# A change to a kernel

A Trainium2 kernel in raw Bass. Each change is traced through the code before it is run; then its result is given, and at the end why.

## The inputs

From the reference program:

~~~python
D_MODEL = 2048
BATCH = 1
SEQ = 256
DEPTH = 2
PLE_DIM = 256
D_A = D_MODEL // 2
A_GROUPS = 8
CONV_A_WIDTH = 31
D_B = D_MODEL // 2
RG_HEADS = 8
RG_HEAD_DIM = D_B // RG_HEADS
CONV_B_WIDTH = 4
RG_C = 8.0
SB_HEADS = 16
SB_HEAD_DIM = D_MODEL // SB_HEADS
BLOCK_Q = 128
D_FF = 4 * D_MODEL
N_EVEN = (DEPTH + 1) // 2
N_ODD = DEPTH // 2
EPS = 1e-6
D_IN_REC = 2 * D_A + 2 * D_B
kernel_name = "hybrid_conformer_rglru_stickbreaking_trunk"
_drawn_inputs = setup_inputs
def setup_inputs(seed: int = 0) -> dict:
    key = jax.random.key(seed)
    ks = jax.random.split(key, 32)
    f32 = jnp.float32
    nrm = lambda k, shape, fan_in: jax.random.normal(k, shape, f32) * (fan_in ** -0.5)
    gain = lambda k, shape: 1.0 + 0.05 * jax.random.normal(k, shape, f32)
    small = lambda k, shape: 0.02 * jax.random.normal(k, shape, f32)
    a_c = jax.random.uniform(ks[16], (N_EVEN, D_B), f32, 0.9, 0.999)
    a0 = a_c ** (1.0 / RG_C)
    rg_lambda = jnp.log(a0) - jnp.log1p(-a0)
    return {
        "x": jax.random.normal(ks[0], (BATCH, SEQ, D_MODEL), f32),
        "p": jax.random.normal(ks[1], (DEPTH, BATCH, SEQ, PLE_DIM), f32),
        "norm_mix_g": gain(ks[2], (DEPTH, D_MODEL)),
        "norm_mlp_g": gain(ks[3], (DEPTH, D_MODEL)),
        "norm_ple_g": gain(ks[4], (DEPTH, D_MODEL)),
        "norm_f_g": gain(ks[5], (D_MODEL,)),
        "w_in_rec": nrm(ks[6], (N_EVEN, D_MODEL, D_IN_REC), D_MODEL),
        "conv_a_w": nrm(ks[7], (N_EVEN, CONV_A_WIDTH, D_A), CONV_A_WIDTH),
        "conv_a_b": small(ks[8], (N_EVEN, D_A)),
        "ln_a_g": gain(ks[9], (N_EVEN, D_A)),
        "ln_a_b": small(ks[10], (N_EVEN, D_A)),
        "conv_b_w": nrm(ks[11], (N_EVEN, CONV_B_WIDTH, D_B), CONV_B_WIDTH),
        "conv_b_b": small(ks[12], (N_EVEN, D_B)),
        "w_rg_a": nrm(ks[13], (N_EVEN, RG_HEADS, RG_HEAD_DIM, RG_HEAD_DIM), RG_HEAD_DIM),
        "b_rg_a": small(ks[14], (N_EVEN, D_B)),
        "w_rg_x": nrm(ks[15], (N_EVEN, RG_HEADS, RG_HEAD_DIM, RG_HEAD_DIM), RG_HEAD_DIM),
        "b_rg_x": small(ks[17], (N_EVEN, D_B)),
        "rg_lambda": rg_lambda,
        "w_out_rec": nrm(ks[18], (N_EVEN, D_A + D_B, D_MODEL), D_A + D_B),
        "w_qkv": nrm(ks[19], (N_ODD, D_MODEL, 3 * D_MODEL), D_MODEL),
        "w_o_attn": nrm(ks[20], (N_ODD, D_MODEL, D_MODEL), D_MODEL),
        "w_mlp_up": nrm(ks[21], (DEPTH, D_MODEL, D_FF), D_MODEL),
        "w_mlp_down": nrm(ks[22], (DEPTH, D_FF, D_MODEL), D_FF),
        "w_ple_proj": nrm(ks[23], (DEPTH, PLE_DIM, D_MODEL), PLE_DIM),
        "w_ple_gate": nrm(ks[24], (DEPTH, D_MODEL, D_MODEL), D_MODEL),
    }
def setup_inputs(seed=0):
    import zlib
    import numpy as np
    out = dict(_drawn_inputs(seed))
    spreads = {}
    factors = {'norm_ple_g': 7.326, 'conv_a_b': 3.157, 'ln_a_b': 6.832, 'b_rg_a': 52.824, 'b_rg_x': 29.04}
    for name, (base, spread) in spreads.items():
        noise = np.random.default_rng([zlib.crc32(name.encode()), seed]).standard_normal(out[name].shape)
        drawn = base * np.exp(spread * noise) if base else spread * noise
        out[name] = __import__('jax').numpy.asarray(drawn.astype(out[name].dtype))
    for name, factor in factors.items():
        out[name] = (out[name] * factor).astype(out[name].dtype)
    return out
~~~

## The kernel

This version passes the check below. Parts that the changes do not touch are left out, as marked.

~~~python
from contextlib import ExitStack
import concourse.bass as bass
from concourse import mybir
P = 128
D = 2048
T = 256
DA = D // 2
DB = D // 2
CA = 31
CB = 4
DH = 128
NT = D // P
NG = D // T
NRAW = 4
NSPL = 8
EPS = 1e-6
PAD_A = CA - 1
PAD_B = CB - 1
XRP = PAD_B + T + 1
ALU = mybir.AluOpType
ACT = mybir.ActivationFunctionType
F32 = mybir.dt.float32
F32R = mybir.dt.float32r
AX_X = mybir.AxisListType.X
G_REC, C_REC = 0, 2
C_RG = 16
G_GLU, C_GLU = 8, 34
G_OUTB, C_OUTB = 16, 66
G_PLE0, C_PLE0 = 24, 82
G_OUTA, C_OUTA = 32, 87
G_MLP0, C_MLP0 = 40, 103
G_GATE0, C_GATE0 = 104, 359
G_QKV, C_QKV = 112, 391
G_PLE1, C_PLE1 = 136, 487
G_OUT1, C_OUT1 = 144, 492
G_MLP1, C_MLP1 = 152, 524
G_GATE1, C_GATE1 = 216, 780
# ... lines 38 to 50 stand in the diff
def pool_adds(pair, k):
    return pair * (TAPS_POOL - 1) + max(k, 1)
LAM_STEPS = 17
OUT_PIECES = ((0, 2), (2, 6), (6, 11), (11, 16))
SUMMED = tuple(k for k in range(C_GLU + 17, C_PLE0, 2) if (k - C_GLU - 17) % 8 < 6)
def cuts(m):
    return m - sum(1 for k in SUMMED if k < m)
def sums(m):
    return sum(1 for k in SUMMED if k < m and k % NSPL == m % NSPL)
GAIN = 0
CONV_A_W = GAIN + 7 * NT
CONV_A_B = CONV_A_W + 8 * CA
LN_G = CONV_A_B + 8
LN_B = LN_G + 8
CONV_B_W = LN_B + 8
CONV_B_B = CONV_B_W + 8 * CB
RG_BA = CONV_B_B + 8
RG_BX = RG_BA + 8
LAMBDA = RG_BX + 8
NPAR = LAMBDA + 8
def trunk(nc, xT, pT, par, w_in, w_rg_a, w_rg_x, w_out, w_qkv, w_o, w_up, w_down, w_proj, w_gate, outT):
    with ExitStack() as ctx:
        def sb(name, shape, dt=F32):
            return ctx.enter_context(nc.sbuf_tensor(name, shape, dt))
        def sem(name):
            return ctx.enter_context(nc.semaphore(name))
        raw = sb("raw", [P, NRAW, 4, 256])
        spl = sb("spl", [P, NSPL, 4, 2, 256], F32R)
        h = sb("h", [P, NT, T])
        cross = sb("cross", [P, 2, T])
        tv = sb("tv", [P, 2, T])
        nacc = sb("nacc", [P, T])
        rB = sb("rB", [P, T])
# ... lines 84 to 94 left out
        XA = sb("XA", [P, NT, 2, T], F32R)
        with nc.sbuf_tensor("glu", [P, 8, PAD_A + T], F32) as glu, \
                nc.sbuf_tensor("xrp", [P, 2, XRP], F32) as xrp, \
                nc.sbuf_tensor("rest", [P, 8 * 2 * T - 8 * (PAD_A + T) - 2 * XRP], F32) as rest, \
                nc.sbuf_tensor("rg", [P, 8, 2, T], F32) as rg:
            prod = rest[:, 0:NPROD * T].rearrange("p (k n) -> p k n", k=NPROD)
        XB = sb("XB", [P, NT, 2, T], F32R)
        with nc.sbuf_tensor("qk0", [P, 2, 2, 2, T], F32R) as qk0, nc.sbuf_tensor("v0", [P, 2, 2, T], F32R) as v0, \
                nc.sbuf_tensor("te", [P, 2, 384], F32) as te:
            pass
        pp = sb("pp", [P, NT, T])
        with nc.sbuf_tensor("wrg", [P, 2, 4, 2, 256], F32R) as wrg:
            pass
        with nc.sbuf_tensor("mlt", [P, 8, T], F32) as mlt, nc.sbuf_tensor("dec", [P, 8, T], F32) as dec:
            pass
        with nc.sbuf_tensor("y", [P, 8, T], F32) as y, nc.sbuf_tensor("y2", [P, T], F32) as y2, \
                nc.sbuf_tensor("dg", [P, NDG, P], F32) as dg, nc.sbuf_tensor("ident", [P, P], F32) as ident:
            pass
        qk1 = sb("qk1", [P, 2, 2, 2, T], F32R)
        v1 = sb("v1", [P, 2, 2, T], F32R)
# ... lines 115 to 118 left out
        Z = ctx.enter_context(nc.psum_tensor("Z", [P, 2, 512], F32))
# ... lines 120 to 130 left out
        first_lo = sem("first_lo")
        half_done = sem("half_done")
        half_cross = sem("half_cross")
        half_step = sem("half_step")
        half_scaled = sem("half_scaled")
        half_sig = sem("half_sig")
        half_h = sem("half_h")
        half_sq = sem("half_sq")
        ident_ready = sem("ident_ready")
        rstd_spread = sem("rstd_spread")
        consts_ready = sem("consts_ready")
        cross_copied = sem("cross_copied")
        sum_ready = sem("sum_ready")
        res_ready = sem("res_ready")
        sq_ready = sem("sq_ready")
        res_hi = sem("res_hi")
        sq_folded = sem("sq_folded")
        res_tiles = sem("res_tiles")
        nacc_clear = sem("nacc_clear")
        stat_ready = sem("stat_ready")
        root_ready = sem("root_ready")
        rstd_ready = sem("rstd_ready")
        up_relu = sem("up_relu")
        up_sq = sem("up_sq")
        up_hi = sem("up_hi")
        up_tiles = sem("up_tiles")
        gate_scaled = sem("gate_scaled")
        gate_sig = sem("gate_sig")
        gate_mul = sem("gate_mul")
# ... lines 160 to 165 stand in the diff
        ln_sum = sem("ln_sum")
        dg_ready = sem("dg_ready")
        dg_used = sem("dg_used")
        conv_taken = sem("conv_taken")
        xr_step = sem("xr_step")
        xr_hi = sem("xr_hi")
        xr_tiles = sem("xr_tiles")
        gr_scaled = sem("gr_scaled")
        gr_ready = sem("gr_ready")
        rg_done = sem("rg_done")
        rg_act = sem("rg_act")
        rg_vec = sem("rg_vec")
        ln_part = sem("ln_part")
        ln_stat = sem("ln_stat")
        ln_act = sem("ln_act")
        ln_vec = sem("ln_vec")
        qk_scaled = sem("qk_scaled")
        qk_hi = sem("qk_hi")
        qk_split = sem("qk_split")
        z_ready = sem("z_ready")
        z_abs = sem("z_abs")
        z_exp = sem("z_exp")
        z_log = sem("z_log")
        soft_raw = sem("soft_raw")
        soft_ready = sem("soft_ready")
        soft_hi = sem("soft_hi")
        soft_split = sem("soft_split")
        logw_ready = sem("logw_ready")
        logw_cut = sem("logw_cut")
# ... lines 195 to 210 left out
        def counts(base, turns):
            return base > 0 or not isinstance(turns, int)
        def crossed(g):
            return g - (32 if g >= G_MLP0 else 0) - (8 if g >= G_OUT1 else 0)
        def lo_there(engine, m, it):
            if m in SUMMED:
                engine.wait_ge(lo_summed[m % NSPL], 16 * sums(m) + 16)
            elif counts(m + 1, it):
# ... lines 219 to 221 left out
        def par_col(c):
            return params[:, bass.ds(c, 1)]
        def gain(n, t):
            return par_col(t + (GAIN + n * NT))
        block = ctx.enter_context(nc.Block())
        @block.sync
        def _(sp):
# ... lines 229 to 231 left out
            def load_group(m, it, w, col, row0=0, rows=(0, 4, 8, 12)):
                for j, r in enumerate(rows):
# ... lines 234 to 295 left out
            for j, w in enumerate((w_rg_a, w_rg_x)):
# ... lines 297 to 325 left out
            for q, (t0, t1) in enumerate(OUT_PIECES):
# ... lines 327 to 331 left out
        def _(pool):
# ... lines 333 to 336 left out
            pool.memset(glu[:, :, 0:PAD_A], 0.0)
# ... lines 338 to 341 left out
            pool.affine_select(out=tl[:, 0, P:2 * P], in_=tl[:, 0, 0:P], compare_op=ALU.is_ge, fill=0.0, base=0,
                               pattern=[[-1, P]], channel_multiplier=1)
            pool.affine_select(out=ident[:, :], in_=y2[:, 0:P], compare_op=ALU.is_equal, fill=0.0, base=0,
                               pattern=[[-1, P]], channel_multiplier=1)
            pool.affine_select(out=mask[:, :], in_=tl[:, 1, 0:P], compare_op=ALU.is_gt, fill=0.0, base=0,
                               pattern=[[1, P]], channel_multiplier=-1).then_inc(consts_ready, 1)
            for n, m in enumerate(SUMMED):
# ... lines 349 to 353 left out
                for k in range(max(1, turn * TAPS_POOL // 3), (turn + 1) * TAPS_POOL // 3):
                    pool.wait_ge(prod_ready, pair * TAPS_POOL + k + 1)
                    o = y[:, 2 * pair, :]
                    if k == 1:
                        pool.tensor_tensor(o, prod[:, prod_slot(pair, 0), :], prod[:, prod_slot(pair, 1), :],
                                           ALU.add).then_inc(pool_step, 1)
                    else:
                        pool.wait_ge(pool_step, pool_adds(pair, k - 1))
                        pool.tensor_tensor(o, o, prod[:, prod_slot(pair, k), :], ALU.add).then_inc(pool_step, 1)
# ... lines 363 to 370 left out
            pool.affine_select(out=tl[:, 1, 0:P], in_=tl[:, 0, 0:P], compare_op=ALU.is_equal, fill=0.0, base=0,
                               pattern=[[-1, P]], channel_multiplier=1).then_inc(ident_ready, 1)
        @block.tensor
        def _(pe):
# ... lines 375 to 415 left out
            def small_gemm(g, m, x, tiles, rows, mid=None):
                pe.wait_ge(sum_ready, g - 1 if g == G_GLU else g - 2 if g - G_GLU < 3 else g - 3)
                for j, row in enumerate(rows):
# ... lines 419 to 429 left out
            def gemm(g, gi, m, it, x, tiles=None, rows=(0, 4, 8, 12), tokens_out=False, mid=None, releases=1, sums=None):
                if sums is not None:
                    pe.wait_ge(sum_ready, sums)
                elif counts(g - 1, gi):
                    pe.wait_ge(sum_ready, gi + (g - 1))
                for j, row in enumerate(rows):
# ... lines 436 to 453 left out
            def stats(n, columns=False):
# ... lines 455 to 457 left out
                mm = pe.matmul(Z[:, 0, 0:256], onesD[:, :], nacc[:, :], start=True, stop=True)
                if columns:
                    for t in range(2):
                        mm = pe.matmul(Z[:, 0, 256 + t:257 + t], nacc[:, t * P:(t + 1) * P], onesD[:, 0:1],
# ... lines 462 to 479 left out
            def scores(pr, i, s):
# ... lines 481 to 484 left out
                for e in range(2):
                    for kt, cols, qs in ((0, slice(0, 256), slice(0, 256)), (1, slice(256, 384), slice(P, 256))):
                        kc = slice(kt * P, (kt + 1) * P)
                        for n, (kh, qh) in enumerate(((0, 0), (0, 1), (1, 0))):
                            mm = pe.matmul(Z[:, e, cols], k[:, e, kh, kc], q[:, e, qh, qs],
                                           start=(n == 0 and kt == 0), stop=False, skip_group_check=True)
                mm.then_inc(z_ready, 1)
            def suffix_sums(pr, i):
                pe.wait_ge(soft_split, i * 2 + (pr + 1))
                for e in range(2):
                    for hl in range(2):
                        pe.matmul(Z[:, e, 0:384], ngtri[:, :], ws[:, e, hl, 0:384],
                                  start=False, stop=False, skip_group_check=True)
                        mm = pe.matmul(Z[:, e, P:256], ngone[:, :], ws[:, e, hl, 256:384],
                                       start=False, stop=(hl == 1), skip_group_check=True)
                mm.then_inc(logw_ready, 1)
            def values(pr, i, s):
# ... lines 502 to 506 left out
                for e in range(2):
                    hc = slice(e * P, (e + 1) * P)
                    for kt, cols, wc in ((0, slice(0, 256), slice(0, 256)), (1, slice(P, 256), slice(256, 384))):
                        for n, (vh, wh) in enumerate(((0, 0), (0, 1), (1, 0))):
# ... lines 511 to 540 left out
            def by_halves(g, m, x):
                b = 2 * (g % 2)
                pe.wait_ge(sum_ready, g - 1)
                for o in range(2):
                    c = slice(o * P, (o + 1) * P)
                    for j in range(4):
# ... lines 547 to 555 left out
                        else:
                            for q in range(4):
                                for n, (wh, xh) in enumerate(((0, 0), (0, 1), (1, 0))):
# ... lines 559 to 562 left out
            def last_stats():
                pe.wait_ge(sq_folded, 111)
                for t in range(2):
                    pe.matmul(Z[:, 0, t:t + 1], nacc[:, t * P:(t + 1) * P], onesD[:, 0:1],
                              start=(t == 0), stop=False, skip_group_check=True)
                pe.wait_ge(half_sq, 2)
                for t in range(2):
                    mm = pe.matmul(Z[:, 0, t:t + 1], tv[:, 1, t * P:(t + 1) * P], onesD[:, 0:1],
# ... lines 571 to 602 left out
            def rg_head(pair, j):
# ... lines 604 to 607 left out
                B, x = (Z, O)[pair % 2][:, j, :], XB[:, 8 + 2 * pair + j, :, :]
                for a in range(2):
                    w = wrg[:, a, pair, :, j * P:(j + 1) * P]
                    for n, (wh, xh) in enumerate(((0, 0), (0, 1), (1, 0))):
                        mm = pe.matmul(B[:, a * T:(a + 1) * T], w[:, wh, :], x[:, xh, :], start=(a == 0 and n == 0),
# ... lines 613 to 619 left out
            rg_head(0, 1)
            gemm(G_REC + 5, 0, C_REC + 20, 0, XA)
            rg_head(1, 0)
            rg_head(1, 1)
            gemm(G_REC + 6, 0, C_REC + 24, 0, XA)
            rg_head(2, 0)
            rg_head(2, 1)
            gemm(G_REC + 7, 0, C_REC + 28, 0, XA)
            rg_head(3, 0)
            rg_head(3, 1)
            def conv(pair, part, parts):
                if part == 0 and pair == 0:
                    pe.wait_ge(rg_act, 7)
                if part == 0:
                    pe.wait_ge(glu_ready, pair + 1)
                if part == 0 and pair >= 2:
                    pe.wait_ge(conv_taken, pair - 1)
                n = TAPS_PE[pair]
                for k in range(part * n // parts, (part + 1) * n // parts):
                    tap = taps_upto(pair) + k
                    pe.wait_ge(dg_ready, tap + 1)
                    pe.matmul(O[:, pair % 2, 0:256], dg[:, tap % NDG, :], glu[:, bass.ds(pair * 2 + 1, 1), k:k + T],
                              start=(k == 0), stop=(k == n - 1), skip_group_check=True).then_inc(dg_used, 1)
            rows = (0, 4, 8, 12)
            small_gemm(G_GLU, C_GLU, XA, None, rows)
            small_gemm(G_GLU + 1, C_GLU + 4, XA, None, rows)
            for c in range(1, 4):
                small_gemm(G_GLU + 2 * c, C_GLU + 8 * c, XA, None, rows, None if c == 1 else lambda: conv(c - 2, 2, 3))
                small_gemm(G_GLU + 2 * c + 1, C_GLU + 8 * c + 4, XA, None, rows, lambda: conv(c - 1, 0, 3))
                conv(c - 1, 1, 3)
# ... lines 650 to 660 stand in the diff
            mlp(G_MLP0, C_MLP0, XA, XB, 8, 1, 0)
            after_norm(G_GATE0, C_GATE0, XA, 16, 2)
            def pair(s, i, first):
                g, m = G_QKV + 3 * s, C_QKV + 12 * s
                if first:
                    first_pair(g, m, XB, after_res(24), lambda: stats(3, columns=True))
                else:
                    gemm(g, i * 6, m, i * 3, XB)
                    gemm(g + 1, i * 6, m + 4, i * 3, XB, mid=lambda: suffix_sums(s - 1, i))
                gemm(g + 2, i * 6, m + 8, i * 3, XB, tokens_out=True,
                     mid=None if first else lambda: values(s - 1, i, (s - 1) % 2))
                scores(s, i, s)
            pair(0, 0, True)
            pair(1, 0, False)
            with pe.Fori(1, 4) as i:
                pair(0, i, False)
                pair(1, i, False)
            ple(G_PLE1, C_PLE1, 1, range(8))
            suffix_sums(7, 0)
            square(G_OUT1, C_OUT1, XA, [(att_tiles, 2 * j + 2) for j in range(4)], lambda: values(7, 0, 1))
            mlp(G_MLP1, C_MLP1, XB, XA, 32, 4, 32)
            after_norm(G_GATE1, C_GATE1, XB, 40, 5, halves=True)
            last_stats()
        @block.scalar
        def _(act):
            def copy(out, in_, scale=1.0):
                return act.activation(out, in_, ACT.Copy, scale=scale)
            def split(m, it=0):
                if m < CHUNKS:
                    act.wait_ge(raw_landed[m % NRAW], it * (16 * 8 // NRAW) + 16 * (m // NRAW + 1))
# ... lines 691 to 719 left out
            def norm(n, columns=False):
                act.wait_ge(stat_ready, n + 1)
                r = act.activation(rB[:, :], Z[:, 0, 0:256], ACT.Sqrt, bias=epsb[:, :])
                if columns:
                    r = act.activation(rC[:, :], Z[:, 0, 256:258], ACT.Sqrt, bias=epsb[:, :])
# ... lines 725 to 727 left out
            def res_his(t0, n, X):
                for j in range(2):
                    r = act.activation(X[:, bass.ds(t0 + j, 1), 0, :], h[:, bass.ds(t0 + j, 1), :], ACT.Identity,
                                       scale=gain(n, t0 + j))
                r.then_inc(res_hi, 1)
            def residual(added, hidx, t0, n, X):
# ... lines 734 to 737 left out
                else:
                    act.wait_ge(sq_ready, hidx - 31)
                    for j in range(2):
                        hj = h[:, bass.ds(t0 + j, 1), :]
                        r = act.activation(hj, hj, ACT.Identity, scale=gain(n, t0 + j))
# ... lines 743 to 802 left out
            def last_gate(g, n):
                act.wait_ge(sum_ready, g)
                for o in range(2):
# ... lines 806 to 810 left out
                    if o == 1:
                        act.activation(lamc[:, 0:1], epsb[:, :], ACT.Sqrt)
                        act.wait_ge(stat_ready, 7)
                        act.activation(rC[:, :], Z[:, 0, 0:2], ACT.Sqrt, bias=epsb[:, :]).then_inc(root_ready, 1)
# ... lines 815 to 818 left out
                    act.activation(h[:, 14 + o, :], h[:, 14 + o, :], ACT.Identity,
                                   scale=gain(n, 14 + o)).then_inc(out_scaled, 1)
            act.dma_start(params[:, 0:CONV_A_W], par[:, 0:CONV_A_W]).then_inc(par_landed, 16)
            act.dma_start(params[:, CONV_A_W:], par[:, CONV_A_W:]).then_inc(par_rest, 16)
            act.wait_ge(consts_ready, 2)
            act.activation(small[:, 3, 0:1], epsb[:, :], ACT.Identity)
# ... lines 825 to 845 left out
            act.activation(small[:, 1, :], small[:, 0, :], ACT.Exp, scale=-1.0).then_inc(lam_exp, 1)
# ... lines 847 to 852 left out
            def head_sigmoids(pair):
                act.wait_ge(rg_done, pair * 2 + 2)
                for j in range(2):
                    for a, bias in enumerate((RG_BA, RG_BX)):
                        r = act.activation(rg[:, 2 * pair + j, a, :], (Z, O)[pair % 2][:, j, a * T:(a + 1) * T],
                                           ACT.Sigmoid, bias=par_col(2 * pair + bias + j))
# ... lines 859 to 899 left out
            def rg_exp(half):
                act.wait_ge(lam_chain, LAM_STEPS)
                act.wait_ge(rg_act, (2, 7)[half])
                for t in range(4 * half, 4 * half + 4):
                    r = act.activation(dec[:, t, :], rg[:, t, 0, :], ACT.Exp, scale=nlamc[:, t:t + 1])
                r.then_inc(rg_act, 1)
            def rg_tanh(half):
                for t in range(4 * half, 4 * half + 4):
                    r = act.activation(mlt[:, t, :], rg[:, t, 0, :], ACT.Tanh, scale=lamc[:, t:t + 1])
# ... lines 909 to 923 left out
            split(18)
            take_cross(G_REC + 2, 0, (chunk_used, 12))
            split(19)
            round_x(0)
            gelu_gate(0)
            for m in range(20, 24):
                split(m)
            round_x(1)
            split(24)
            take_cross(G_REC + 3, 0, (chunk_used, 16))
            split(25)
            gelu_gate(1)
            rec_pair(2)
            rec_pair(3)
            split(C_GLU + NSPL)
            rg_sqrt(1)
            split(C_GLU + NSPL + 1)
            split(C_GLU + NSPL + 2)
            split(C_GLU + NSPL + 3)
            split(C_GLU + NSPL + 4)
            split(C_GLU + NSPL + 5)
            glu_gate(0)
            split(C_GLU + NSPL + 6)
            split(C_GLU + NSPL + 7)
            def tap_matrices(pair, part, parts):
                n = TAPS_PE[pair]
                for k in range(part * n // parts, (part + 1) * n // parts):
                    tap = taps_upto(pair) + k
                    if tap >= NDG:
# ... lines 953 to 958 stand in the diff
                    j, g = FIRSTS + k, pair * TAPS_POOL + k
                    if g >= NPROD:
                        act.wait_ge(pool_step, pool_adds((g - NPROD) // TAPS_POOL, (g - NPROD) % TAPS_POOL))
# ... lines 962 to 967 stand in the diff
                    if 1 <= q < 7:
                        products(c - 1, q - 1)
                    if c == 1 and q == 4:
                        act.wait_ge(rg_vec, 12)
                        copy(XB[:, 8:16, 0, :], pp[:, 0:8, :]).then_inc(rg_act, 1)
                glu_gate(c)
            act.wait_ge(rg_vec, 11)
            glu_pair(1)
            for c in range(2, 4):
                glu_pair(c)
            def ple_out(g, m, layer, units):
                for u in units:
                    if u == 0:
                        act.wait_ge(sum_ready, g)
                    act.wait_ge(*((ple_done, 7 * layer + u + 1) if u < 7 else (chunk_used, m + 5)))
                    copy(pp[:, 2 * u:2 * u + 2, :], ps[:, (g + u) % 4, :]).then_inc(sum_ready, 1)
            def ln_silu(k):
                act.wait_ge(ln_vec, 3 + k)
                for t in range(4 * k, 4 * k + 4):
                    r = act.activation(y[:, t, :], y[:, t, :], ACT.Silu, scale=par_col(LN_G + t), bias=par_col(LN_B + t))
                r.then_inc(ln_act, 1)
# ... lines 989 to 994 stand in the diff
                if s == 7:
                    ln_silu(0)
                for q in range(2):
                    split(C_OUTB + 2 * s + q + NSPL)
                    if 1 <= 2 * s + q < 7:
# ... lines 1000 to 1006 stand in the diff
                    act.wait_ge(ln_stat, 2)
                    act.activation(nacc[:, :], Z[:, 0, 0:256], ACT.Sqrt, bias=epsb[:, :]).then_inc(ln_act, 1)
            ln_silu(1)
            ple_out(G_PLE0, C_PLE0, 0, (0, 1))
            ln_round(1)
            ple_out(G_PLE0, C_PLE0, 0, range(2, 8))
            period(C_PLE0, 0, 5)
            for s in range(NG):
                period(C_OUTA + 2 * s, 0, 2)
                residual((sum_ready, G_OUTA + s + 1), None, 2 * s, 1, XA)
            mlp(G_MLP0, C_MLP0, 0, H_MLP0, 1, XB, 2, XA)
            gates(G_GATE0, C_GATE0, 0, H_GATE0, 2, 3, XB)
            def soft_abs(pr, i):
                act.wait_ge(z_ready, i * 2 + (pr + 1))
                act.activation(te[:, :, :], Z[:, :, 0:384], ACT.Abs).then_inc(z_abs, 1)
            def soft_exp(pr, i):
                act.wait_ge(z_abs, i * 2 + (pr + 1))
                act.activation(te[:, :, :], te[:, :, :], ACT.Exp, scale=-1.0).then_inc(z_exp, 1)
                act.wait_ge(z_exp, i * 2 + (pr + 1))
                act.activation(te[:, :, :], te[:, :, :], ACT.Ln, bias=1.0).then_inc(z_log, 1)
            def soft_round(pr, i):
                act.wait_ge(soft_ready, i * 2 + (pr + 1))
                copy(ws[:, :, 0, :], tl[:, :, :]).then_inc(soft_hi, 1)
            def weights_exp(pr, i):
                act.wait_ge(logw_cut, i * 2 + (pr + 1))
                act.activation(tl[:, :, :], tl[:, :, :], ACT.Exp).then_inc(w_exp, 1)
            def weights_round(pr, i):
                act.wait_ge(w_ready, i * 2 + (pr + 1))
                copy(ws[:, :, 0, :], tl[:, :, :]).then_inc(w_hi, 1)
# ... lines 1036 to 1081 left out
        def _(dve):
# ... lines 1083 to 1110 left out
            def take_sum(g, gi, out=None):
                b = 2 * (g % 2)
                dve.wait_ge(cross_copied, gi + (crossed(g) + 1))
                dve.tensor_tensor(tv[:, :, :] if out is None else out, cross[:, :, :], ps[:, b:b + 2, 0:256],
                                  ALU.add).then_inc(sum_ready, 1)
            def scaled(g, gi, out, done):
                dve.wait_ge(sum_ready, gi + (g + 1))
                dve.tensor_tensor(out, tv[:, :, :], bcast(rB[:, :], 2), ALU.mult).then_inc(done, 1)
# ... lines 1119 to 1130 left out
            def fold(f):
                dve.wait_ge(sq_ready, f + 1)
                dve.tensor_tensor(tv[:, 0, :], tv[:, 0, :], tv[:, 1, :], ALU.add).then_inc(sq_folded, 1)
                dve.wait_ge(sq_folded, f * 2 + 1)
                dve.tensor_tensor(nacc[:, :], nacc[:, :], tv[:, 0, :], ALU.add).then_inc(sq_folded, 1)
                dve.wait_ge(sq_folded, f * 2 + 2)
            def res_los(f, t0, n, X):
                dve.wait_ge(res_hi, f + 1)
                for j in range(2):
                    r = dve.scalar_tensor_tensor(
                        out=X[:, bass.ds(t0 + j, 1), 1, :], in0=h[:, bass.ds(t0 + j, 1), :], scalar=gain(n, t0 + j),
                        in1=X[:, bass.ds(t0 + j, 1), 0, :].bitcast(F32), op0=ALU.mult, op1=ALU.subtract)
                r.then_inc(res_tiles, 1)
            def add_h(hidx, t0):
                ht = h[:, bass.ds(t0, 2), :]
                dve.tensor_tensor(ht, ht, tv[:, :, :], ALU.add).then_inc(res_ready, 1)
# ... lines 1147 to 1151 left out
            def up(g, gi, m, it, u, t0, hid, norm_n=None, first=False):
# ... lines 1153 to 1156 left out
                dve.scalar_tensor_tensor(out=tv[:, :, :], in0=tv[:, :, :], scalar=0.0, in1=bcast(rB[:, :], 2),
                                         op0=ALU.max, op1=ALU.mult).then_inc(up_relu, 1)
# ... lines 1159 to 1165 left out
            def gate(g, gi, m, it, k, f, hidx, t0, n, X, norm_n=None, first=False):
# ... lines 1167 to 1174 left out
                dve.tensor_tensor(tv[:, :, :], tv[:, :, :], pp[:, bass.ds(t0, 2), :], ALU.mult).then_inc(gate_mul, 1)
# ... lines 1176 to 1223 left out
            def last_gate(g, f):
                for o in range(2):
                    v, t, b = tv[:, o, :], 14 + o, 2 * (g % 2) + o
                    if o == 0:
                        dve.wait_ge(half_cross, 1)
                        dve.tensor_tensor(v, cross[:, 0, :], ps[:, b, 0:256], ALU.add).then_inc(half_step, 1)
                        dve.wait_ge(half_step, 1)
                        dve.tensor_tensor(v, v, rB[:, :], ALU.mult).then_inc(half_scaled, 1)
                    else:
                        dve.wait_ge(half_done, 2)
                        dve.tensor_tensor(v, ps[:, b, 0:256], rB[:, :], ALU.mult).then_inc(half_scaled, 1)
                    dve.wait_ge(half_sig, o + 1)
                    dve.tensor_tensor(v, v, pp[:, t, :], ALU.mult).then_inc(half_step, 1)
                    dve.wait_ge(half_step, 2 + o)
                    dve.tensor_tensor(h[:, t, :], h[:, t, :], v, ALU.add).then_inc(half_h, 1)
                    if o == 0:
                        dve.wait_ge(half_sq, 1)
                        dve.tensor_tensor(nacc[:, :], nacc[:, :], v, ALU.add).then_inc(sq_folded, 1)
                    else:
                        dve.wait_ge(half_h, 2)
                        dve.tensor_tensor(v, h[:, t, :], h[:, t, :], ALU.mult).then_inc(half_sq, 1)
# ... lines 1245 to 1268 left out
            def fold_x(k):
# ... lines 1270 to 1272 left out
                dve.tensor_tensor(pp[:, 0:4, :], pp[:, 0:4, :], pp[:, 4 * k:4 * k + 4, :], ALU.add).then_inc(sq_folded, 1)
            xr = xrp[:, :, PAD_B:PAD_B + T]
# ... lines 1275 to 1282 left out
            dve.tensor_tensor(pp[:, 0:2, :], pp[:, 0:2, :], pp[:, 2:4, :], ALU.add).then_inc(sq_folded, 1)
            split(11)
            dve.wait_ge(sq_folded, 4)
            dve.tensor_tensor(nacc[:, :], pp[:, 0, :], pp[:, 1, :], ALU.add).then_inc(sq_folded, 12)
            def short_conv(c):
                for n in range(2 * CB):
# ... lines 1289 to 1291 left out
                    x, w = xrp[:, j, k:k + T].unsqueeze(1), par_col(t * CB + (CONV_B_W + k))
                    o = pp[:, bass.ds(t, 1), :]
                    if k == 0:
                        r = dve.tensor_scalar(o, x, w, par_col(t + CONV_B_B), ALU.mult, ALU.add)
                    else:
                        r = dve.scalar_tensor_tensor(out=o, in0=x, scalar=w, in1=o, op0=ALU.mult, op1=ALU.add)
                    r.then_inc(xr_step, 1)
            def x_value(c):
                take_sum(G_REC, c * 2)
                scaled(G_REC, c * 2, xrp[:, :, PAD_B:PAD_B + T], xr_step)
# ... lines 1302 to 1333 left out
            dve.tensor_tensor(xr, xr, bcast(rB[:, :], 2), ALU.mult).then_inc(xr_step, 1)
            short_conv(0)
            dve.wait_ge(sum_ready, 2)
            dve.tensor_tensor(tv[:, :, :], tv[:, :, :], bcast(rB[:, :], 2), ALU.mult).then_inc(gr_scaled, 1)
# ... lines 1338 to 1344 left out
            dve.tensor_tensor(xr, xr, bcast(rB[:, :], 2), ALU.mult).then_inc(xr_step, 1)
# ... lines 1346 to 1355 left out
            def decay_rates():
                dve.wait_ge(lam_exp, 1)
                link(dve.tensor_scalar(s2, e_, 2.0, None, ALU.add))
                link(dve.reciprocal(s2, s2))
                link(dve.tensor_tensor(s1, e_, s2, ALU.mult))
                link(dve.tensor_tensor(s2, s1, s1, ALU.mult))
                link(dve.tensor_scalar(poly, s2, 1.0 / 17, None, ALU.mult))
                for k in (15, 13, 11, 9, 7, 5, 3):
                    link(dve.scalar_tensor_tensor(out=poly, in0=poly, scalar=1.0 / k, in1=s2, op0=ALU.add, op1=ALU.mult))
                link(dve.scalar_tensor_tensor(out=poly, in0=poly, scalar=1.0, in1=s1, op0=ALU.add, op1=ALU.mult))
                link(dve.tensor_scalar(s2, lam, 0.0, -1.0, ALU.min, ALU.mult))
                link(dve.scalar_tensor_tensor(out=s1, in0=poly, scalar=2.0, in1=s2, op0=ALU.mult, op1=ALU.add))
                link(dve.tensor_scalar(lamc[:, :], s1, 8.0, None, ALU.mult))
                link(dve.tensor_scalar(nlamc[:, :], s1, -8.0, None, ALU.mult))
# ... lines 1370 to 1374 left out
            def rg_input(half):
                dve.wait_ge(rg_act, (2, 7)[half])
                v = i_[:, part(half), :]
                dve.tensor_tensor(v, v, pp[:, part(half), :], ALU.mult).then_inc(rg_vec, 1)
            def rg_decay(half):
                dve.wait_ge(rg_act, (4, 9)[half])
                d = dec[:, part(half), :]
                dve.tensor_tensor(r_[:, part(half), :], d, d, ALU.mult).then_inc(rg_vec, 1)
            def rg_root(half):
                dve.wait_ge(rg_vec, (1, 8)[half])
                v = mlt[:, part(half), :]
                dve.scalar_tensor_tensor(out=v, in0=r_[:, part(half), :], scalar=1.0, in1=v,
                                         op0=ALU.add, op1=ALU.mult).then_inc(rg_vec, 1)
            def rg_drive(half):
# ... lines 1389 to 1391 left out
                dve.tensor_tensor(v, v, mlt[:, part(half), :], ALU.mult).then_inc(rg_vec, 1)
            def rg_scan(half):
                dve.wait_ge(rg_vec, (4, 10)[half])
                for t in range(4 * half, 4 * half + 4):
                    r = dve.tensor_tensor_scan(rg[:, t, 0, :], dec[:, t, :], rg[:, t, 1, :], 0.0, ALU.mult, ALU.add)
                r.then_inc(rg_vec, 1)
            def rg_out(half):
                dve.wait_ge(rg_vec, (5, 11)[half])
                dve.tensor_tensor(pp[:, part(half), :], r_[:, part(half), :],
                                  pp[:, 4 * half + 8:4 * half + 12, :], ALU.mult).then_inc(rg_vec, 1)
# ... lines 1402 to 1407 left out
            def take_scaled(g, m, out):
                dve.wait_ge(chunk_used, m + 4)
                dve.tensor_tensor(out, ps[:, g % 4, :].rearrange("p (o n) -> p o n", o=2), bcast(rB[:, :], 2),
                                  ALU.mult).then_inc(sum_ready, 1)
                dve.wait_ge(sum_ready, g + 1)
            def glu_value(c):
                take_scaled(G_GLU + 2 * c, C_GLU + 8 * c, glu[:, 2 * c:2 * c + 2, PAD_A:])
            def glu_gate(c, meanwhile=None):
# ... lines 1416 to 1419 left out
                gl = glu[:, bass.ds(c * 2, 2), PAD_A:]
                dve.tensor_tensor(gl, gl, tv[:, :, :], ALU.mult).then_inc(glu_ready, 1)
                dve.wait_ge(glu_ready, c + 1)
            dve.wait_ge(gr_ready, 4)
            rg_input(1)
            split(C_REC + NSPL + 30)
            rg_out(0)
            glu_value(0)
            rg_decay(1)
            rg_root(1)
            split(C_REC + NSPL + 31)
            split(C_GLU + NSPL)
            rg_drive(1)
            rg_scan(1)
            split(C_GLU + NSPL + 1)
            split(C_GLU + NSPL + 2)
            rg_out(1)
            split(C_GLU + NSPL + 3)
            split(C_GLU + NSPL + 4)
            glu_gate(0, lambda: split(C_GLU + NSPL + 5))
            split(C_GLU + NSPL + 6)
            split(C_GLU + NSPL + 7)
            def conv(pair, q):
                a = pair % 2 * T
                first, second = Z[:, 0, a:a + T], Z[:, 1, a:a + T]
                base, on_pe = steps_upto(pair), TAPS_PE[pair]
                def seconds(n):
                    return n * (CA - on_pe) // FIRSTS
                if q == 0:
# ... lines 1449 to 1484 stand in the diff
                        continue
                    a = y[:, 0, :] if t == 1 else nacc[:, :]
                    if t > 1:
                        dve.wait_ge(ln_sum, t - 1)
                    r = dve.tensor_tensor(nacc[:, :], a, y[:, t, :], ALU.add)
                    r.then_inc(*((ln_sum, 1) if t < 7 else (ln_part, 1)))
            def glu_pair(c):
                for q in range(8):
                    conv(c - 1, q)
                    split(C_GLU + NSPL + 8 * c + q)
                    if q == 3:
                        glu_value(c)
                        if c >= 2:
                            conv_end(c - 2)
                glu_gate(c)
            for c in range(1, 4):
                glu_pair(c)
            def add_small(g, m, t0):
                dve.wait_ge(chunk_used, m + 2)
                ht = h[:, bass.ds(t0, 2), :]
                dve.tensor_tensor(ht, ht, ps[:, g % 4, :].rearrange("p (o n) -> p o n", o=2), ALU.add).then_inc(sum_ready, 1)
            def tree(out):
                dve.tensor_tensor(dec[:, 0:4, :], dec[:, 0:4, :], dec[:, 4:8, :], ALU.add).then_inc(ln_sum, 1)
                dve.wait_ge(ln_sum, 7)
                dve.tensor_tensor(dec[:, 0:2, :], dec[:, 0:2, :], dec[:, 2:4, :], ALU.add).then_inc(ln_sum, 1)
                dve.wait_ge(ln_sum, 8)
                dve.tensor_tensor(out, dec[:, 0, :], dec[:, 1, :], ALU.add).then_inc(ln_part, 1)
            for s in range(NG):
# ... lines 1513 to 1519 stand in the diff
                        for k in range(2):
# ... lines 1521 to 1527 stand in the diff
                        tree(nacc[:, :])
                add_small(G_OUTB + s, C_OUTB + 2 * s, 2 * s)
                if s == 1:
                    conv_end(2)
                if s == 3:
                    conv_end(3)
            for k in range(2):
                dve.wait_ge(ln_act, 4 + 2 * k)
                lo_of(XB, 4 * k, 4, y[:, 4 * k:4 * k + 4, :]).then_inc(ya_tiles, 1)
            period(C_PLE0, 0, 5)
            dve.wait_ge(ln_vec, 4)
            clear(1)
            for s in range(NG):
                add_small(G_OUTA + s, C_OUTA + 2 * s, 2 * s)
                dve.wait_ge(sum_ready, G_OUTA + s + 1)
                split(C_OUTA + 2 * s + NSPL)
                split(C_OUTA + 2 * s + 1 + NSPL)
                residual(8 + s, 2 * s, 1, XA)
            mlp(G_MLP0, C_MLP0, 0, H_MLP0, 1, XB, 16, 2, XA)
            gates(G_GATE0, C_GATE0, 0, 24, H_GATE0, 2, 3, XB)
            z = Z[:, :, 0:384]
            def keep_earlier_keys(done):
                d = tl[:, :, :].rearrange("p e (b n) -> p e b n", n=P)[:, :, 0:3:2, :]
                dve.tensor_tensor(d, d, mask[:, :].unsqueeze(1).unsqueeze(1).broadcast_to([P, 2, 2, P]),
                                  ALU.mult).then_inc(done, 1)
            def soft_sum(pr, i):
                dve.wait_ge(z_log, i * 2 + (pr + 1))
                dve.scalar_tensor_tensor(out=tl[:, :, :], in0=z, scalar=0.0, in1=te[:, :, :],
                                         op0=ALU.max, op1=ALU.add).then_inc(soft_raw, 1)
# ... lines 1557 to 1575 left out
            def qkv(part, s, i, first=False):
# ... lines 1577 to 1592 left out
                if part == 0:
                    dve.scalar_tensor_tensor(out=tv[:, :, :], in0=tv[:, :, :], scalar=float(DH) ** -0.5,
                                             in1=bcast(rB[:, :], 2), op0=ALU.mult, op1=ALU.mult).then_inc(qk_scaled, 1)
                elif part == 1:
                    dve.tensor_tensor(tv[:, :, :], tv[:, :, :], bcast(rB[:, :], 2), ALU.mult).then_inc(qk_scaled, 1)
                else:
                    for t in range(2):
                        r = dve.tensor_scalar(tv[:, t, :], tv[:, t, :], rC[:, t:t + 1], None, ALU.mult)
# ... lines 1601 to 1627 left out
            for q, (t0, t1) in enumerate(OUT_PIECES):
                dve.wait_ge(out_scaled, (1, 3, 6, 9)[q])
                hq = h[:, t0:t1, :]
                dve.tensor_tensor(hq, hq, bcast(O[:, 0, 0:256], t1 - t0), ALU.mult).then_inc(out_ready, 1)
# ... lines 1632 to 1634 left out
def kernel(x, p, norm_mix_g, norm_mlp_g, norm_ple_g, norm_f_g, w_in_rec, conv_a_w, conv_a_b, ln_a_g, ln_a_b,
# ... lines 1636 to 1641 left out
    taps_a = np.asarray(conv_a_w)[0].reshape(CA, 8, P).transpose(2, 1, 0).reshape(P, 8 * CA)
# ... lines 1643 to 1645 left out
    ins = {
        "xT": np.asarray(x)[0].T, "pT": np.asarray(p)[:, 0].transpose(0, 2, 1), "par": par,
# ... lines 1648 to 1654 left out
    out = nc.dram_tensor("outT", (D, T), F32, kind="ExternalOutput").ap()
    trunk(nc, outT=out, **aps)
    r = run_bass_kernel_spmd(nc, [{f"in_{k}": v for k, v in ins.items()}], core_ids=[0])
    return np.ascontiguousarray(r.results[0]["outT"].T)[None]
~~~

## The check

Each version is built for the chip and then run in the instruction-level simulator with its race detector on. The run must end, and the outputs must be finite and agree with the reference within bounds. A version can fail by a data race, a semaphore race, a deadlock, NaN or inf, wrong values, a read of memory that it has not written, or a refusal by the build. The simulator fills memory that was never written with NaN and refuses most reads of bytes that still belong to an earlier tile. The race detector takes semaphore waits and drains, with what follows from them, as order. Queue order serves between TensorE's matmuls and transposes, except in the row-tile case below; on another engine it does not order a compute instruction's write after an earlier compute instruction's read, whatever the distance. It also counts as data races, when nothing orders them, two engines on one PSUM bank and 32-partition quadrant, reads included; two matmuls from different row tiles of one tiling mode into one bank and quadrant; and two Pool instructions in which different Q7 cores both read or both write the same 16 partitions, the cores being counted from each operand's start partition. A wait on an engine's compute instruction covers its earlier compute instructions. Most reads of SBUF or PSUM bytes last written under another tensor's name are refused, padding included.

## Change 1, to the kernel above

~~~diff
--- before.py
+++ after.py
@@ -38,13 +38,13 @@
 CHUNKS = 812
 H_MLP0, H_GATE0, H_OUT1, H_MLP1, H_GATE1 = 0, 32, 40, 48, 80
 NDG = 22
-TAPS_PE = (13, 12, 12, 12)
+TAPS_PE = (11, 10, 10, 11)
 TAPS_POOL = 12
 FIRSTS = CA - TAPS_POOL
 def taps_upto(pair):
     return sum(TAPS_PE[:pair])
 def steps_upto(pair):
-    return sum(FIRSTS + CA - n for n in TAPS_PE[:pair])
+    return sum(FIRSTS + CA - n - 2 for n in TAPS_PE[:pair])
 NPROD = 5
 def prod_slot(pair, k):
     return (pair * TAPS_POOL + k) % NPROD
@@ -160,6 +160,7 @@
         glu_sig = sem("glu_sig")
         glu_ready = sem("glu_ready")
         conv_step = sem("conv_step")
+        first_taps_ready = sem("first_taps_ready")
         pool_step = sem("pool_step")
         prod_ready = sem("prod_ready")
         conv_mixed = sem("conv_mixed")
@@ -650,11 +651,13 @@
             def ln_mean(n):
                 pe.wait_ge(ln_part, n)
                 pe.matmul(Z[:, 0, 0:256], onesA[:, :], nacc[:, :], start=True, stop=True).then_inc(ln_stat, 1)
-            mids = {0: lambda: conv(2, 2, 3), 4: lambda: ln_mean(1), 6: lambda: ln_mean(2)}
+            mids = {0: lambda: conv(2, 2, 3), 6: lambda: ln_mean(2)}
             for s in range(NG):
+                if s == 5:
+                    ln_mean(1)
                 small_gemm(G_OUTB + s, C_OUTB + 2 * s, XB, [(yb_tiles, 1), (yb_tiles, 2)], (8, 12), mids.get(s))
-                if s < 4:
-                    conv(3, s, 4)
+                if 1 <= s < 4:
+                    conv(3, s - 1, 3)
             ple(G_PLE0, C_PLE0, 0, range(8))
             for s in range(NG):
                 small_gemm(G_OUTA + s, C_OUTA + 2 * s, XB, [(ya_tiles, 1), (ya_tiles, 2)], (0, 4))
@@ -953,6 +956,15 @@
                         act.wait_ge(dg_used, tap + 1 - NDG)
                     act.activation(dg[:, tap % NDG, :], ident[:, :], ACT.Copy,
                                    scale=par_col((pair * 2 + 1) * CA + (CONV_A_W + k))).then_inc(dg_ready, 1)
+            def first_taps(pair):
+                act.wait_ge(glu_ready, pair + 1)
+                if pair >= 2:
+                    act.wait_ge(conv_taken, pair - 1)
+                a = pair % 2 * T
+                for j, k in enumerate((0, TAPS_PE[pair])):
+                    act.activation(Z[:, j, a:a + T], glu[:, 2 * pair + j, k:k + T], ACT.Identity,
+                                   bias=par_col(pair * 2 + j + CONV_A_B),
+                                   scale=par_col((pair * 2 + j) * CA + (CONV_A_W + k))).then_inc(first_taps_ready, 1)
             def products(pair, turn):
                 act.wait_ge(glu_ready, pair + 1)
                 for k in range(turn * TAPS_POOL // 6, (turn + 1) * TAPS_POOL // 6):
@@ -962,6 +974,7 @@
                     copy(prod[:, prod_slot(pair, k), :], glu[:, 2 * pair, j:j + T],
                          par_col(2 * pair * CA + (CONV_A_W + j))).then_inc(prod_ready, 1)
             def glu_pair(c):
+                first_taps(c - 1)
                 for q in range(8):
                     tap_matrices(c - 1, q, 8)
                     split(C_GLU + NSPL + 8 * c + q)
@@ -989,6 +1002,7 @@
             def ln_round(k):
                 act.wait_ge(ln_act, 3 + 2 * k)
                 copy(XB[:, 4 * k:4 * k + 4, 0, :], y[:, 4 * k:4 * k + 4, :]).then_inc(ln_act, 1)
+            first_taps(3)
             for s in range(NG):
                 if s < 4:
                     tap_matrices(3, s, 4)
@@ -1000,7 +1014,7 @@
                         products(3, 2 * s + q - 1)
                     if s == 7 and q == 0:
                         ln_round(0)
-                    if s == 4 and q == 0:
+                    if s == 4 and q == 1:
                         act.wait_ge(ln_vec, 1)
                         act.activation(dec[:, :, :], y[:, :, :], ACT.Square).then_inc(ln_act, 1)
                 if s == 5:
@@ -1449,36 +1463,37 @@
                     dve.wait_ge(glu_ready, pair + 1)
                 for n in range(q * FIRSTS // 8, (q + 1) * FIRSTS // 8):
                     x, w = glu[:, 2 * pair, n:n + T], par_col(pair * (2 * CA) + (CONV_A_W + n))
-                    if n == 0:
-                        r = dve.tensor_scalar(first, x, w, par_col(pair * 2 + CONV_A_B), ALU.mult, ALU.add)
-                    else:
-                        dve.wait_ge(conv_step, base + n + seconds(n - 1))
-                        r = dve.scalar_tensor_tensor(out=first, in0=x, scalar=w, in1=first, op0=ALU.mult, op1=ALU.add)
-                    r.then_inc(conv_step, 1)
-                    if seconds(n + 1) > seconds(n):
-                        j = seconds(n)
+                    if n == 1:
+                        dve.wait_ge(first_taps_ready, 2 * pair + 1)
+                    elif n > 1:
+                        dve.wait_ge(conv_step, base + n - 1 + max(0, seconds(n - 1) - 1))
+                    if n > 0:
+                        dve.scalar_tensor_tensor(out=first, in0=x, scalar=w, in1=first, op0=ALU.mult,
+                                                 op1=ALU.add).then_inc(conv_step, 1)
+                    for j in range(seconds(n), seconds(n + 1)):
                         x = glu[:, 2 * pair + 1, on_pe + j:on_pe + j + T]
                         w = par_col(pair * (2 * CA) + (CONV_A_W + CA + on_pe + j))
-                        if j == 0:
-                            r = dve.tensor_scalar(second, x, w, par_col(pair * 2 + (1 + CONV_A_B)), ALU.mult, ALU.add)
-                        else:
-                            n0 = max(k for k in range(n) if seconds(k + 1) > seconds(k))
-                            dve.wait_ge(conv_step, base + n0 + 1 + j)
-                            r = dve.scalar_tensor_tensor(out=second, in0=x, scalar=w, in1=second,
+                        if j == 1:
+                            dve.wait_ge(first_taps_ready, 2 * pair + 2)
+                        elif j > 1:
+                            n0 = max(k for k in range(n + 1) if seconds(k) <= j - 1)
+                            dve.wait_ge(conv_step, base + n0 + j - 1)
+                        if j > 0:
+                            o = y[:, 2 * pair + 1, :] if j == CA - on_pe - 1 else second
+                            r = dve.scalar_tensor_tensor(out=o, in0=x, scalar=w, in1=second,
                                                          op0=ALU.mult, op1=ALU.add)
-                        r.then_inc(conv_step, 1)
+                            r.then_inc(conv_step, 1)
                 if q == 7:
                     dve.wait_ge(conv_step, steps_upto(pair + 1))
             def conv_end(pair):
                 dve.wait_ge(dg_used, taps_upto(pair + 1))
                 a = pair % 2 * T
-                dve.tensor_copy(y[:, 2 * pair + 1, :], Z[:, 1, a:a + T]).then_inc(conv_mixed, 1)
                 dve.wait_ge(pool_step, pool_adds(pair, TAPS_POOL - 1))
                 first = y[:, 2 * pair, :]
                 dve.tensor_tensor(first, first, Z[:, 0, a:a + T], ALU.add).then_inc(conv_mixed, 1)
-                dve.wait_ge(conv_mixed, 2 * pair + 2)
                 second = y[:, 2 * pair + 1, :]
                 dve.tensor_tensor(second, second, O[:, pair % 2, 0:256], ALU.add).then_inc(conv_taken, 1)
+                dve.wait_ge(conv_mixed, pair + 1)
                 dve.wait_ge(conv_taken, pair + 1)
                 for t in (2 * pair, 2 * pair + 1):
                     if t == 0:
@@ -1513,7 +1528,7 @@
                 for q in range(2):
                     if s < 4:
                         conv(3, 2 * s + q)
-                    if s == 6 and q == 0:
+                    if s == 6 and q == 1:
                         dve.wait_ge(ln_act, 2)
                         dve.reciprocal(nacc[:, :], nacc[:, :]).then_inc(ln_vec, 1)
                         dve.wait_ge(ln_vec, 2)
@@ -1521,7 +1536,7 @@
                             yk = y[:, 4 * k:4 * k + 4, :]
                             dve.tensor_tensor(yk, yk, bcast(nacc[:, :], 4), ALU.mult).then_inc(ln_vec, 1)
                     split(C_OUTB + 2 * s + q + NSPL)
-                    if s == 4 and q == 0:
+                    if s == 4 and q == 1:
                         dve.wait_ge(ln_stat, 1)
                         dve.tensor_tensor(y[:, :, :], y[:, :, :], bcast(Z[:, 0, 0:256], 8), ALU.subtract).then_inc(ln_vec, 1)
                         dve.wait_ge(ln_act, 1)
~~~

### Trace

**Step 1, hunks in order.**
- `TAPS_PE` drops to (11, 10, 10, 11) and `steps_upto` loses 2 per pair (`conv_step` bases).
- A new semaphore `first_taps_ready` is added.
- PE: `ln_mean(1)` moves from the middle of group 4 to before group 5. `conv(3, …)` goes from four parts at s=0..3 to three parts at s=1..3.
- ACT: new `first_taps(pair)` writes `Z[:, 0/1, a:a+T]` from `glu`. It is called at each `glu_pair` start and once before the OUTB loop. The Square moves to q==1.
- DVE `conv`: tap 0 of both chains is removed, and the last tap of the second chain writes `y[:, 2*pair+1]`. `conv_end` loses its copy, with one `conv_mixed` per pair.
- DVE: the reciprocal and the subtract move from q==0 to q==1.

**Step 2, step counts.** Per pair the first chain increments for n=1..18 (18), and the second for j=1..CA-n-1. The total is FIRSTS-1+CA-n-1, matching `FIRSTS + CA - n - 2`: 37, 38, 38, 37. The wait in `if q == 7` therefore asks for exactly what is issued.

**Step 3, chain waits by hand.** For on_pe=11, seconds(n)=n*20//19: 0,1,2,…,18, then 20 at n=19.
- n=0 issues nothing (j=0 skipped).
- n=1: first waits `first_taps_ready` 2p+1; j=1 waits 2p+2. Two steps issued.
- n=2: first waits base+1+max(0, 1-1)=base+1, which is first(1). j=2 has n0=1 and waits base+1+1=base+2, which is second(1). Correct.
- n=18: first waits base+17+16=base+33. After n=17, 17+17=34 steps exist, and first(17) is number 33. j=18 has n0=17 and waits base+34; j=19 has n0=18 and waits base+18+18=base+36. By then 18 firsts and 18 seconds exist, so j=18 is number 36. Correct.

For on_pe=10, seconds(9)=9 and seconds(10)=11, so n=9 takes j=9 and j=10. j=10 has n0=9 and waits base+18: nine firsts plus nine seconds. j=11 at n=10 has n0=9 (seconds(10)=11 > 10) and waits base+19, which is j=10's number. First(10) waits base+9+8=base+17: nine firsts and seconds 1..8, with first(9) the 17th. Correct.

**Step 4, values of the first taps.** `for j, k in enumerate((0, TAPS_PE[pair]))` takes bias `pair*2 + j + CONV_A_B`, weight column `(pair*2+j)*CA + CONV_A_W + k` and input `glu[:, 2*pair+j, k:k+T]`. The removed tap 0 lines used the same three. PE covers taps 0..n-1 of the odd tile; DVE and ACT cover n..30. No tap is lost or doubled.

**Step 5, legality.** ACTIVATE computes func(scale*in+bias) with per-partition operands, and the Trainium skill's PSUM page permits 4-byte ScalarE writes; Z is F32. The last tap reads one PSUM tensor (`in1=second`) and writes SBUF, within the one-PSUM-input rule.

**Step 6, can ACT and DVE meet in a Z bank?** The Trainium skill's PSUM page makes this a collision even on disjoint columns. `first_taps(p)` starts after `glu_ready` p+1, raised by DVE's `glu_gate(p)`.
- p=1: that gate follows `conv(0, 7)`, which waits for all its steps.
- p=2: it also follows `conv_end(0)` (c=2, q==3); p=3 follows `conv_end(1)`. So DVE's earlier Z accesses are finished.
- DVE's next Z access is n=1 of `conv(p, 0)`, waiting for 2p+1; it enters bank 0 while ACT may be in bank 1. Bank 1 waits for 2p+2. `conv_end(2)` at s=1 comes after those waits.

No overlap is found. FIFO increments on one engine make 2p+1 mean bank 0.

**Step 7, ACT's own earlier Z reads.** Queue order does not order ACT's write after its sigmoid reads of Z. `head_sigmoids` raises `rg_act` on hidden lines, and DVE's `rg_input(1)` waits `(2, 7)[half]`=7 before `glu_gate(0)`. PE's `conv` also treats 7 as all heads read. ACT then waits `glu_ready` 1, so the order passes through DVE. The increment itself is left out, but 7 is what `rg_exp(1)` needs to read all of rg.

**Step 8, bytes of `glu` and `y`.** The pad memset precedes Pool's `consts_ready` increment, and ACT waits `consts_ready` 2; the body is covered by `glu_ready`. `y[:, 2p+1]` is now written earlier. y and mlt, opened in successive freed blocks, may share bytes: mlt's last printed reader is `rg_drive(1)`, and `rg_scan` waits `rg_vec` 10 after it. Pool writes the even tiles, so there is no clash. `conv_end` reads the odd tile after the q==7 wait, replacing the removed `conv_mixed` wait. It waits `conv_mixed` pair+1 and `conv_taken` pair+1 before summing: one of each per pair.

**Step 9, deadlock through the new ACT wait?** `first_taps(c-1)` blocks ACT on `glu_ready` c. For c above 1, that needs DVE splits up to C_GLU+NSPL+8(c-1)+7, cut by ACT in its previous `glu_pair`, and ACT's `glu_gate(c-1)`, also earlier.
- PE must finish G_GLU+2(c-1)+1, whose middle `conv(c-2, 0, 3)` needs three taps of pair c-2, made in the previous `glu_pair`.
- `conv_taken` 1 and 2 come from `conv_end(0)` and `conv_end(1)`, before `glu_ready` 3 and 4.
- dg slots: pair 3 has taps 31..41, needing at most `dg_used` 20, within pairs 0 and 1.

No cycle appears.

**Step 10, pair 3 on PE.** Parts reach taps 3, 7, 11 at s=1,2,3. ACT has made 5, 8, 11 by its s=1,2,3, each needing only earlier groups' chunks. `conv_end(3)` at s==3 waits `dg_used` 42, the new sum of `TAPS_PE`. Bank O 1 was released by `conv_taken` 2, and `conv_end(2)` reads O 0.

**Step 11, layer-norm moves.** DVE at s=4, q=1 does split(C_OUTB+17), needing chunk C_OUTB+9 used by group 4; then waits `ln_stat` 1. PE issues `ln_mean(1)` after group 4 and needs only `ln_part` 1 from `conv_end(3)` at s==3. ACT cuts C_OUTB+17 before its wait on `ln_vec` 1, and Square then lets DVE reach `tree`. `ln_mean(2)` sits inside group 6; ACT waits for it at the end of s=5. DVE at s=6, q=0 needs chunk C_OUTB+12, the first of group 6, and q==1 waits `ln_act` 2. ACT's s=7 `ln_silu(0)` waits `ln_vec` 3 from there. All progress. The Z accesses run mean, subtract, tree, mean, Sqrt, each through a semaphore.

**Step 12, weighing.** No fault is found. The riskiest new access is ACT's write of Z beside DVE's chains, closed by `act.wait_ge(glu_ready, pair + 1)` on one side and the `first_taps_ready` waits on the other. What remains uncertain lies in left-out lines, chiefly the `rg_act` increments and Pool's turns. The forecast is a pass.

Verdict before the run: it passes the check (chance of passing: 84 in 100).

### Result

The version passed the check.

## Why change 1 passed

A near version deadlocked:

~~~text
DeadlockException: Deadlock detected!
simulate(): machine quiescent with 9 timeline(s) still parked — deadlock:
  Core 0: DVE waits for an instruction of its own.
  The program has branches, so an instruction said to be still to come may never run.
  Core 0: DVE is stuck at I-12646 (EventSemaphore, just before kernel.py:1101): conv_step (Sem155) is 36 and must be >= 37. DVE I-12656 (TensorScalarPtr, kernel.py:1471) would add 1, but comes 6 instructions after this wait, on the same engine; 107 more instructions would add to it.
[cut]
~~~

From that version to this one:

~~~diff
--- before.py
+++ after.py
@@ -39,5 +39,5 @@
 H_MLP0, H_GATE0, H_OUT1, H_MLP1, H_GATE1 = 0, 32, 40, 48, 80
 NDG = 22
-TAPS_PE = (11, 11, 11, 12)
+TAPS_PE = (11, 10, 10, 11)
 TAPS_POOL = 12
 FIRSTS = CA - TAPS_POOL
@@ -1471,6 +1471,5 @@
                         dve.scalar_tensor_tensor(out=first, in0=x, scalar=w, in1=first, op0=ALU.mult,
                                                  op1=ALU.add).then_inc(conv_step, 1)
-                    if seconds(n + 1) > seconds(n):
-                        j = seconds(n)
+                    for j in range(seconds(n), seconds(n + 1)):
                         x = glu[:, 2 * pair + 1, on_pe + j:on_pe + j + T]
                         w = par_col(pair * (2 * CA) + (CONV_A_W + CA + on_pe + j))
@@ -1478,5 +1477,5 @@
                             dve.wait_ge(first_taps_ready, 2 * pair + 2)
                         elif j > 1:
-                            n0 = max(k for k in range(n) if seconds(k + 1) > seconds(k))
+                            n0 = max(k for k in range(n + 1) if seconds(k) <= j - 1)
                             dve.wait_ge(conv_step, base + n0 + j - 1)
                         if j > 0:
~~~

The easiest place to break is the second chain's loop. FIRSTS is 19, while the second chain has CA - on_pe taps: 20 for 11 PE taps and 21 for 10. So `seconds` must advance by 2 in some trip. With 11, `seconds(18)` is 18 and `seconds(19)` is 20; with 10, trips 9 and 18 each take two. `for j in range(seconds(n), seconds(n + 1)):` issues both.

The near version had `if seconds(n + 1) > seconds(n):` with `j = seconds(n)`, one tap per trip. For pair 0 with 11 taps that gives 18 first steps and taps 1 to 18 of the second chain, 36 in all. `dve.wait_ge(conv_step, steps_upto(pair + 1))` asks for 19 + 20 - 2 = 37. The message says just that: 36, must be >= 37, with the next increment behind the wait on the same engine. In the earlier kernel, 13 or 12 PE taps left 18 or 19 second taps, so one per trip was enough.

The new `n0` line is needed too. At n=18, j=19 must wait for base+36, the number of j=18; the old formula gives base+35, which is only the first chain's step. The rule comes from the code's own counts and the message.

On a chip. No chip run of this version is shown, and a pass in the simulator leaves that open.

The trace in hindsight. The forecast was right. Step 3 decided it: it ran n=18 with both j=18 and j=19 and reached base+34 and base+36, and it checked the double trip n=9 for 10 taps. Recounting gives the same values, and step 2's 37, 38, 38, 37 also hold. Two details are false, though neither changes the verdict. Step 7 says `rg_exp(1)` needs 7 to read all of rg, but its loop reads only `rg[:, t, 0, :]` for tiles 4 to 7. Step 11 lists `tree` among the Z accesses, but `tree` touches only dec and nacc. Step 2 said the wait asks for exactly what is issued before the loop was walked; step 3 supplied the proof. Step 7 rests on left-out `rg_act` increments. Step 8's overlap of y and mlt is hedged. The pass settles the doubts about `rg_act` and Pool's turns for the checker only.

To carry over. When a change moves taps between engines and one chain is paced by another's trip count, recount the items due per trip, above all where the paced chain becomes longer. Then compare the increments issued with the closing wait, and check that each in-place step waits for its own predecessor's number.
